# A change to a kernel

A Trainium2 kernel in Tile. Each change is traced through the code before it is run; then its result is given, and at the end why.

## The inputs

From the reference program:

~~~python
D_MODEL = 1024
BATCH = 1
SEQ = 512
DEPTH = 1
CHUNK = 64
N_HEADS_A = 4
HEAD_DIM_A = 64
WIDTH_A = N_HEADS_A * 2 * HEAD_DIM_A
Q_BLOCK = 128
N_HEADS_B = 8
HEAD_DIM_B = 64
WIDTH_B = N_HEADS_B * HEAD_DIM_B
N_PREV_CHUNKS = 8
REL_CLIP = 128
IN_COLS = 3 * WIDTH_A + 3 * WIDTH_B + 2 * D_MODEL
N_EXPERTS = 32
TOP_K = 4
D_FF = 1024
SWIGLU_ALPHA = 1.702
SWIGLU_LIMIT = 7.0
EXPERT_BLOCK = 128
DEEPNORM_ALPHA = (2 * DEPTH) ** 0.25
DEEPNORM_BETA = (8 * DEPTH) ** -0.25
LN_EPS = 1e-5
HEAD_DIM = D_MODEL // 16
NSA_HEADS = 6
NSA_KV_GROUPS = 2
NSA_HPG = NSA_HEADS // NSA_KV_GROUPS
CMP_BLOCK = 32
CMP_STRIDE = 16
CMP_HIDDEN = 2 * HEAD_DIM
SLC_BLOCK = 64
SLC_TOPN = 16
WINDOW = 512
NSA_QBLOCK = 64
FORCE_BONUS = 1000.0
NEG_BIG = -1e30
LB_FLOOR = 1e-30
SB_HEADS = 4
SB_QBLOCK = 128
HG_HEADS = 6
HG_KDIM = HEAD_DIM
HG_VDIM = HEAD_DIM
HG_CHUNK = 64
NUM_BUCKETS = 32
MAX_DISTANCE = 128
D_NSA = NSA_HEADS * HEAD_DIM
D_KV = NSA_KV_GROUPS * HEAD_DIM
D_SB = SB_HEADS * HEAD_DIM
def setup_inputs(seed=0):
    out = dict(first_inputs(seed))
    for name, value in second_inputs(seed + 1).items():
        if name != "x":
            out[name + "_2"] = value
    return out
def setup_inputs(seed=0):
    import zlib
    import numpy as np
    out = dict(_drawn_inputs(seed))
    spreads = {}
    factors = {'b_gate': 8.0,
     'lambda_q1': 24.477,
     'lambda_k1': 3.869,
     'lambda_q2': 4.906,
     'lambda_k2': 6.718,
     'subln_w': 5.452,
     'rel_bias': 8.0,
     'w_branch_b': 3.459,
     'b_router': 8.0,
     'b_exp_in': 8.0,
     'b_exp_out': 8.0,
     'cmp_pos_2': 8.0,
     'w_ck1_2': 5.547,
     'w_ck2_2': 5.529,
     'hg_norm_w_2': 5.943,
     'rel_bias_2': 5.089,
     'ln_b_2': 2.667}
    for name, (base, spread) in spreads.items():
        noise = np.random.default_rng([zlib.crc32(name.encode()), seed]).standard_normal(out[name].shape)
        drawn = base * np.exp(spread * noise) if base else spread * noise
        out[name] = jnp.asarray(drawn.astype(out[name].dtype))
    for name, factor in factors.items():
        out[name] = (out[name] * factor).astype(out[name].dtype)
    return out
~~~

## The kernel

This version passes the check below. Parts that the changes do not touch are left out, as marked.

~~~python
from contextlib import ExitStack, contextmanager
import numpy as np
import concourse.bacc as bacc
import concourse.bass as bass
import concourse.mybir as mybir
import concourse.tile as tile
from concourse._compat import with_exitstack
from concourse.bass_utils import run_bass_kernel_spmd
F32 = mybir.dt.float32
FR = mybir.dt.float32r
BF = mybir.dt.bfloat16
I32 = mybir.dt.int32
U32 = mybir.dt.uint32
AF = mybir.ActivationFunctionType
OP = mybir.AluOpType
AX = mybir.AxisListType
NEG = -1.0e30
ALPHA = 2.0 ** 0.25
NS, NH = 17, 10
LL = 4, 3
CE = 24
LP = 1
SM = 4
XO = "g0123"
MA, ME, MP, MV = 8, 14, 24, 34
HO, HI = 6, 3
W2 = 25
L2 = 1, 1
WC = 3
PV = (0,)
YS = ()
QT = "S"
MB = 0
SE = 12
PG = ()
FI = -1
RP = 1
HP = 50
F1, F2, F3 = "svpbqc", "h", "z"
WS, WN, WZ = 34, 78, 50
ZO = 3, 0, 1, 4, 2
FL, FS, FB = 9, 2, 0
AE = 29
RQ, LQ, S2 = 0, 0, 1
PO = (0, 1, 8, 12)
HK = (4, 5)
GE = 2
NL = "aAzZxyvw"
CH = "zZ"
P2 = 0
PB = 0
LE = 1
PS = (3,)
HF = 160
GX = 10
OL, OS, OL2, OS2, OE = 1, 1, 6, 0, 20
PK = [(k, i) for k in range(3) for i in range(4) if k < 2 or i]
GMAX = 7.0 * (1.0 + float(np.tanh(7.0 * 0.851)))
def f(ap):
    return ap.bitcast(F32)
def mix_in(main, fill, nm, nf):
    i = j = 0
    for _ in main:
        i += 1
        while j * nm < i * nf:
            j += 1
            if next(fill, 1):
                break
    for _ in fill:
        pass
def weave(*gs):
    gs = [[0.0, 1.0 / n, g] for g, n in gs]
    while gs:
        x = min(gs, key=lambda x: x[0])
        x[0] += x[1]
        if next(x[2], 1):
            gs.remove(x)
        else:
            yield
class K:
    def __init__(self, tc, ctx, a, out, dbg):
        self.tc, self.nc, self.a, self.out, self.dbg = tc, tc.nc, a, out, dbg
        E = ctx.enter_context
        self.const = E(tc.tile_pool(name="const", bufs=1))
        self.S = E(tc.tile_pool(name="S", bufs=NS))
        self.W = E(tc.tile_pool(name="W", bufs=2))
        self.P = E(tc.tile_pool(name="P", bufs=2, space=bass.MemoryType.PSUM))
        self.D = E(tc.tile_pool(name="D", bufs=1, space=bass.MemoryType.DRAM))
        self.n = self.nsc = 0
        self.ws_init()
    def uid(self, s):
        self.n += 1
        return f"{s}_{self.n}"
    def slot(self, shape, dt=FR, name="s", tag=None):
        small = tag == "H" if tag else int(np.prod(shape[1:])) <= 1024
        return self.S.tile(shape, dt, name=self.uid(name), tag="H" if small else "S", bufs=NH if small else NS)
    def ps(self, shape, tag, bufs):
        return self.P.tile(shape, F32, name=self.uid(tag), tag=tag, bufs=bufs)
    def mm(self, shape=(128, 512)):
        return self.ps(list(shape), "mm", 4)
    def tp(self, shape=(128, 4, 128)):
        return self.ps(list(shape), "tp", 2)
    def sc(self, shape=(128, 512)):
        return self.ps(list(shape), "sc", 2)
    def scm(self):
        self.nsc += 1
        return self.mm() if SM and self.nsc % SM == 0 else self.sc()
    def w(self, shape, dt, tag, bufs=2):
        return self.W.tile(shape, dt, name=self.uid(tag), tag=tag, bufs=bufs)
    def mm3(self, out, l, r, start, stop, **kw):
        (lh, ll), (rh, rl) = l, r
        mm = self.nc.tensor.matmul
        mm(out, lh, rh, start=start, stop=False, **kw)
        mm(out, lh, rl, start=False, stop=False, **kw)
        return mm(out, ll, rh, start=False, stop=stop, **kw)
    def mm3s(self, ops, start, stop):
        for x, y in ((0, 0), (0, 1), (1, 0)):
            for out, l, r in ops:
                self.nc.tensor.matmul(out, l[x], r[y], start=start and x == y, stop=stop and x == 1)
    def split(self, src, hi, lo, scale=1.0, eng=None):
        nc = self.nc
        h = nc.scalar.activation(hi, src, AF.Copy, scale=scale)
        if scale == 1.0:
            l = (eng or nc.vector).tensor_tensor(lo, src, f(hi), op=OP.subtract)
        else:
            l = nc.vector.scalar_tensor_tensor(lo, src, scale, f(hi), op0=OP.mult, op1=OP.subtract)
        return h, l
    @contextmanager
    def behind(self, *ins):
        here = self.nc.cur_bb.bb.instructions
        with ExitStack() as st:
            for i in ins:
                if i is not None and any(x is i.ins for x in here):
                    st.enter_context(self.tc.issue_after(i.ins))
            yield
    def ws_init(self):
        self.plan, self.raws, self.ready = [], [], []
        self.ws_ld = self.ws_sp = self.ws_used = 0
        self.last_hi = self.last_lo = None
        self.look_l, self.look_s = 2, 1
        self.ws_cap = self.moe_at = 1 << 30
    def ws_add(self, shape, *pieces, joint=False, extra=False):
        self.plan.append((shape, pieces, joint, extra))
    def ws_cols(self, w, c0, n):
        w3 = w.rearrange("(k p) c -> p k c", p=128)[:, :, c0:c0 + n]
        self.ws_add([128, w3.shape[1], n], (lambda r: r, w3))
    def ws_wide(self, w, c0):
        w3 = w.rearrange("(k p) c -> p k c", p=128)
        for x in range(2):
            self.ws_add([128, 4, 512], (lambda r: r, w3[:, 4 * x:4 * x + 4, c0:c0 + 512]))
    def mm_wide(self, ps, l, w, c=0, n=512):
        for k in range(8):
            self.mm3(ps, l(k), (w[k // 4][0][:, k % 4, c:c + n], w[k // 4][1][:, k % 4, c:c + n]), k == 0, k == 7)
# ... lines 154 to 176 left out
    def ws_get(self):
        i = self.ws_used
        self.ws_used += 1
        self.ws_pump(i + 1 + self.look_s + self.look_l, i + 1 + self.look_s)
        r = self.ready[i]
        self.ready[i] = None
        return r
    def gb(self, g, b):
        t = self.slot([128, 2, 1024], F32, "gb")
        for i, n in enumerate((g, b)):
            ap = self.a[n]
            self.nc.sync.dma_start(t[:, i, :], bass.AP(tensor=ap.tensor, offset=ap.offset, ap=[[0, 128], [1, 1024]]))
        return t[:, 0, :], t[:, 1, :]
    def consts(self):
        nc, c = self.nc, self.const
        t = self.w([128, 512], I32, "s")
        nc.gpsimd.iota(t[:, :128], pattern=[[1, 128]], base=0, channel_multiplier=-1)
        self.ident = c.tile([128, 128], F32, name="ident")
        nc.vector.tensor_scalar(self.ident, t[:, :128], 0.0, None, op0=OP.is_equal)
        self.ones = c.tile([128, 128], F32, name="ones")
        nc.vector.memset(self.ones, 1.0)
        self.eps = c.tile([128, 1], F32, name="eps")
        nc.vector.memset(self.eps, 1e-5)
        self.mhalf = c.tile([128, 8], F32, name="mhalf")
        nc.vector.memset(self.mhalf, -0.5)
    def dists(self):
        nc = self.nc
        self.dist = self.slot([128, 512], F32, "dist")
        t2 = self.w([128, 512], I32, "s")
        nc.gpsimd.iota(t2, pattern=[[1, 512]], base=-384, channel_multiplier=-1)
        nc.scalar.activation(self.dist, t2, AF.Abs)
# ... lines 208 to 226 left out
        for i, sl in enumerate(sls):
# ... lines 228 to 230 left out
    def transp(self, src, i, hi, lo):
        nc = self.nc
        for g in range(2):
            tp = self.tp()
            for k in range(4):
                nc.tensor.transpose(tp[:, k, :], src[:, (4 * g + k) * 128:(4 * g + k + 1) * 128], self.ident)
            self.split(tp, hi[g][:, :, i * 128:(i + 1) * 128], lo[g][:, :, i * 128:(i + 1) * 128])
    def block1(self):
# ... lines 239 to 242 left out
        xT = [xs[i // 2][:, i % 2, :] for i in range(4)]
# ... lines 244 to 251 left out
        def gate_cols(n):
            jj, t, x = n // 4, n // 2 % 2, n % 2
            self.ws_cols(w_in, 3072 + t * 1024 + jj * 256 + 128 * x, 128)
# ... lines 255 to 281 left out
        hd = self.D.tile([512, 1024], F32, name="hd")
# ... lines 283 to 290 left out
        def proj_t(ps, w, c):
            for k in range(8):
                self.mm3(ps, (w[0][:, k, c:c + 128], w[1][:, k, c:c + 128]), rt(k), k == 0, k == 7)
                yield
# ... lines 295 to 328 left out
        def scores(qk, i, biases):
            kl = (i + 1) * 128
            sc = [self.sc() for _ in range(2)]
            q = slice(i * 128, i * 128 + 128)
            ps = [slice(0, 64), slice(64, 128)]
            self.mm3s([(sc[s][:, :kl], (qk[p, 0, 0, q], qk[p, 0, 1, q]), (qk[p, 1, 0, :kl], qk[p, 1, 1, :kl]))
                       for s, p in enumerate(ps)], True, True)
            return [self.softmax_exp(sc[s], kl, biases[s][:, 512 - kl:]) for s in range(2)]
# ... lines 337 to 345 left out
            def finish(i, p0):
                self.pT(p0, i, aT[:, i, :])
                yield
                self.pv(o, i, lambda kt: vt[:, kt, vc], aT[:, i, :])
# ... lines 350 to 388 left out
            def finish(i, ps):
                for s, p0 in enumerate(ps):
                    self.pT(p0, i, aTs[s][:, i, :])
                yield
                self.pv2(o, i, lambda s, kt: vt[:, kt, vc[s]], lambda s: aTs[s][:, i, :])
                yield
                yield
# ... lines 396 to 411 left out
        def gate(n):
            jj, t, x = n // 4, n // 2 % 2, n % 2
            if n % 4 == 0:
                gts[jj] = self.slot([128, 2, 2, 512], F32, "gt")
            ps = self.mm()
            yield from proj_t(ps, self.ws_get(), 0)
            j = 8 * t + 2 * jj + x
            nc.scalar.activation(gts[jj][:, t, x, :], ps, AF.Tanh, scale=0.5, bias=hbg[:, j:j + 1])
        mTh = [self.slot([128, 4, 512], FR, "mTh") for _ in range(2)]
        mTl = [self.slot([128, 4, 512], FR, "mTl") for _ in range(2)]
        def branch(hf):
            for q in range(4):
# ... lines 424 to 428 left out
                for t in range(2):
                    ps = self.mm()
                    for k in range(4):
                        cs = slice(q % 2 * 128, q % 2 * 128 + 128)
                        self.mm3(ps, (wts[t][0][:, k, cs], wts[t][1][:, k, cs]),
                                 (outT[t][0][k], outT[t][1][k]), k == 0, k == 3)
# ... lines 435 to 440 left out
        def fill(u):
            if u < 7:
                yield from unit_proj(u + 1)
            for n in range(u, GX if u == 7 else u + 1):
                yield from gate(n)
        first = unit_proj(0)
        for i in range(4):
            h = self.slot([128, 1024], F32, "h4")
            with tc.high_priority(HP):
                self.ln(xT[i], g, b, h, "p", LP)
                self.transp(h, i, hTh, hTl)
            if i == FI:
# ... lines 453 to 460 left out
        lam4 = self.slot([128, 4, 64], F32, "lam4")
        for j, n in enumerate(("lambda_q1", "lambda_k1", "lambda_q2", "lambda_k2")):
            nc.scalar.dma_start(lam4[:, j, :], bass.AP(tensor=a[n].tensor, offset=a[n].offset, ap=[[0, 128], [1, 64]]))
        sub = c.tile([128, 1], F32, name="sub")
        nc.scalar.dma_start(sub, a["subln_w"].rearrange("(p o) -> p o", o=1))
        bgate = c.tile([128, 16], F32, name="bgate")
        nc.scalar.dma_start(bgate, a["b_gate"])
        lamj = self.w([128, 512], F32, "s")[:, :64]
        lams = c.tile([128, 4], F32, name="lams")
# ... lines 470 to 473 left out
        nlam = c.tile([128, 1], F32, name="nlam")
        nc.vector.scalar_tensor_tensor(nlam, lams[:, 1:2], -0.2, lams[:, 0:1], op0=OP.add, op1=OP.subtract)
        nc.vector.tensor_scalar(sub, sub, 0.8, None, op0=OP.mult)
        hbg = c.tile([128, 16], F32, name="hbg")
        nc.vector.tensor_scalar(hbg, bgate, 0.5, None, op0=OP.mult)
        for u in range(8):
            if u == 2:
                rbd = self.D.tile([128, 8, 384], F32, name="rbd")
                nrb0 = c.tile([128, 8], F32, name="nrb0")
                for hf in range(2):
                    rb = self.slot([128, 4, 384], F32, "rb")
                    nc.scalar.dma_start(rb[:, :, 127:384],
                                        bass.AP(tensor=a["rel_bias"].tensor, offset=a["rel_bias"].offset + hf * 4 * 257,
                                                ap=[[0, 128], [257, 4], [1, 257]]))
                    nc.vector.tensor_copy(rb[:, :, 0:127], rb[:, :, 127:128].to_broadcast([128, 4, 127]))
                    nc.vector.tensor_scalar(rb, rb, -1.0, None, op0=OP.mult)
                    nc.gpsimd.dma_start(rbd[:, 4 * hf:4 * hf + 4, :], rb)
# ... lines 491 to 518 left out
        h1d = self.D.tile([512, 1024], F32, name="h1d")
        self.h1d = h1d
        def sink(i, h1):
            if not S2:
                yield
            tk = slice(128 * i, 128 * i + 128)
            nc.scalar.dma_start(h1d[tk, :], h1)
            if self.dbg == "h1":
                nc.sync.dma_start(self.out[tk, :], h1)
            self.route_t(i, h1)
            if S2:
                yield
            self.route(i)
# ... lines 532 to 536 left out
        def w_in(e):
            for k in range(8):
                n = 1024 if e == 0 and k in HK else 2048
                for c in range(0, 2048, n):
                    self.ws_add([128, n], (lambda r: r, a["w_exp_in"][e, k * 128:(k + 1) * 128, c:c + n]),
                                extra=n == 1024)
        def w_out(e):
            for k in range(4):
                self.ws_add([128, 2, 1024], (lambda r: r, a["w_exp_out"][e, k * 256:(k + 1) * 256, :]
                                             .rearrange("(p k) c -> p k c", k=2)))
# ... lines 547 to 553 left out
    def moe_consts(self):
# ... lines 555 to 557 left out
        self.br = c.tile([128, 32], F32, name="br")
        ap = a["b_router"]
        nc.scalar.dma_start(self.br, bass.AP(tensor=ap.tensor, offset=ap.offset, ap=[[0, 128], [1, 32]]))
        it = self.w([128, 512], I32, "s")
        nc.gpsimd.iota(it[:, :128], pattern=[[1, 128]], base=1, channel_multiplier=0)
        self.iota1 = c.tile([128, 128], F32, name="iota1")
        nc.vector.tensor_copy(self.iota1, it[:, :128])
        self.iota32 = c.tile([128, 32], F32, name="iota32")
        nc.vector.tensor_scalar(self.iota32, self.iota1[:, :32], -1.0, None, op0=OP.add)
        it = self.w([128, 512], I32, "s")
        nc.gpsimd.iota(it[:, :128], pattern=[[1, 128]], base=0, channel_multiplier=-1)
        self.tri = c.tile([128, 128], BF, name="tri")
        nc.vector.tensor_scalar(self.tri, it[:, :128], 0.0, None, op0=OP.is_gt)
        self.onesb = c.tile([128, 128], BF, name="onesb")
        nc.vector.memset(self.onesb, 1.0)
        self.pidx = c.tile([128, 1], F32, name="pidx")
        nc.vector.tensor_scalar(self.pidx, it[:, 0:1], -1.0, None, op0=OP.mult)
        self.pbig = c.tile([128, 1], F32, name="pbig")
        nc.vector.tensor_scalar(self.pbig, self.pidx, 4096.0, None, op0=OP.add)
        self.pidx1 = c.tile([128, 1], F32, name="pidx1")
        nc.vector.tensor_scalar(self.pidx1, self.pidx, 1.0, None, op0=OP.add)
        e64 = c.tile([128, 32], FR, name="e64")
        nc.gpsimd.memset(f(e64), 0.0)
        for i in range(2):
            sl = slice(32 * i, 32 * i + 32)
            nc.vector.tensor_copy(e64[sl, :], self.ident[sl, sl])
        self.e64 = e64
        self.selb = c.tile([128, 4, 32], BF, name="selb")
        self.posm = c.tile([128, 4, 32], F32, name="posm")
        self.V = c.tile([128, 4, 32, 6], BF, name="V")
        for i in range(4):
            nc.vector.memset(self.V[:, i, :, 1], 128.0 * i - 4096.0)
        self.m6 = c.tile([128, 6], F32, name="m6")
        nc.vector.memset(self.m6, 1.0)
        nc.vector.memset(self.m6[:, 3:4], 0.0)
        self.gate_in, self.hx = {}, {}
        self.G = c.tile([128, 4, 32], F32, name="G")
        self.ybuf = self.D.tile([2048, 1024], F32, name="ybuf")
        self.identb = c.tile([128, 128], BF, name="identb")
        nc.vector.tensor_copy(self.identb, self.ident)
    def oh4(self, ixf):
        oh = self.w([128, 4, 32], F32, "oh4", 1)
        self.nc.vector.tensor_tensor(oh, self.iota32[:, None, :].to_broadcast([128, 4, 32]),
                                     ixf[:, :, None].to_broadcast([128, 4, 32]), op=OP.is_equal)
        return oh
    def route_t(self, i, h1):
        nc = self.nc
        hx = self.hx[i] = self.slot([128, 8, 128], F32, "hx")
        for g in range(2):
            tp = self.tp()
            for k in range(4):
                nc.tensor.transpose(tp[:, k, :], h1[:, (4 * g + k) * 128:(4 * g + k + 1) * 128], self.ident)
            nc.scalar.copy(hx[:, 4 * g:4 * g + 4, :], tp)
    def route(self, i):
        nc, hx = self.nc, self.hx.pop(i)
        ps = self.sc()
# ... lines 614 to 624 left out
        sel = self.w([128, 32], F32, "sel")
        nc.vector.tensor_reduce(out=sel, in_=oh.rearrange("p j e -> p e j"), axis=AX.X, op=OP.add)
        nc.vector.tensor_copy(self.selb[:, i, :], sel)
        pp = self.sc()
# ... lines 629 to 631 left out
        cs = self.w([128, 32], F32, "cs")
        nc.vector.tensor_tensor_scan(cs, sel, self.iota32[:, 0:1].to_broadcast([128, 32]), 0.0, op0=OP.add, op1=OP.add)
        nc.vector.tensor_scalar(self.V[:, i, :, 2], cs, -1.0, 512.0, op0=OP.add, op1=OP.mult)
        nc.vector.tensor_scalar(self.V[:, i, :, 0], self.posm[:, i, :], -1.0, self.pidx1, op0=OP.mult, op1=OP.add)
        self.gate_in[i] = mx, ixf
    def gates_of(self, i):
        nc = self.nc
        mx, ixf = self.gate_in.pop(i)
        nm = self.w([128, 1], F32, "nm")
        nc.vector.tensor_scalar(nm, mx[:, 0:1], -1.0, None, op0=OP.mult)
        g4 = self.w([128, 4], F32, "g4")
        sm = self.w([128, 1], F32, "gsm")
        nc.scalar.activation(g4, mx[:, 0:4], AF.Exp, bias=nm, accum_out=sm)
        nc.vector.reciprocal(sm, sm)
        nc.vector.tensor_scalar(g4, g4, sm, None, op0=OP.mult)
        oh = self.oh4(ixf)
        nc.vector.tensor_tensor(oh, oh, g4[:, :, None].to_broadcast([128, 4, 32]), op=OP.mult)
        nc.vector.tensor_reduce(out=self.G[:, i, :], in_=oh.rearrange("p j e -> p e j"), axis=AX.X, op=OP.add)
        self.split3(self.G[:, i, :], self.V[:, i, :, 3:6])
    def split3(self, src, dst):
        nc = self.nc
        r = self.w([128, 32], F32, "sp3")[:, :src.shape[1]]
        nc.vector.tensor_copy(dst[:, :, 0], src)
        nc.vector.tensor_tensor(r, src, dst[:, :, 0], op=OP.subtract)
        nc.vector.tensor_copy(dst[:, :, 1], r)
        nc.vector.tensor_tensor(dst[:, :, 2], r, dst[:, :, 1], op=OP.subtract)
    def moe_bias(self):
        nc, a = self.nc, self.a
        self.bin = self.slot([128, 2048], FR, "bin")
        nc.gpsimd.memset(f(self.bin[64:128, :]), 0.0)
        for c in range(2):
            sl = slice(1024 * c, 1024 * c + 1024)
            raw = self.slot([64, 1024], F32, "braw")
            for i in range(2):
                nc.gpsimd.dma_start(raw[32 * i:32 * i + 32, :], a["b_exp_in"][:, sl])
            nc.scalar.activation(self.bin[:64, sl], raw, AF.Copy)
            nc.vector.tensor_tensor(raw[32:64, :], raw[32:64, :], f(self.bin[32:64, sl]), op=OP.subtract)
            nc.scalar.activation(self.bin[32:64, sl], raw[32:64, :], AF.Copy)
    def moe_xg(self):
        xg = self.slot([128, 2, 1024], F32, "xg")
        self.xg = [xg[:, i, :] for i in range(2)]
        for x in self.xg:
            self.nc.gpsimd.memset(x, 0.0)
    def plane_zero(self):
        nc = self.nc
        z = self.slot([128, 1024], F32, "z0")
        nc.gpsimd.memset(z, 0.0)
        for i in range(4):
            nc.scalar.dma_start(self.ybuf[1536 + 128 * i:1664 + 128 * i, :], z)
    def acc_load(self):
        nc = self.nc
        self.acc = [self.slot([128, 2, 1024], F32, "acc") for _ in range(2)]
        bout = self.slot([32, 1024], F32, "bout")
        nc.gpsimd.dma_start(bout, self.a["b_exp_out"])
        for i in range(4):
            nc.gpsimd.dma_start(self.acc[i // 2][:, i % 2, :], self.h1d[128 * i:128 * i + 128, :])
        return bout
    def acc_bias(self, bout):
        nc = self.nc
        for i in range(4):
# ... lines 692 to 695 left out
            for n in range(2):
                pb = self.sc()
                nsl = slice(512 * n, 512 * n + 512)
                nc.tensor.matmul(pb, gT, bout[:, nsl], start=True, stop=True)
                av = self.acc[i // 2][:, i % 2, nsl]
                nc.vector.scalar_tensor_tensor(av, av, ALPHA, pb, op0=OP.mult, op1=OP.add)
    def onehot(self, e):
        oh = self.w([128, 4, 128], BF, "oh", 1)
        self.nc.vector.tensor_tensor(oh, self.iota1[:, None, :].to_broadcast([128, 4, 128]),
                                     self.posm[:, :, e:e + 1].to_broadcast([128, 4, 128]), op=OP.is_equal)
        return oh
    def moe_index(self, e, gates=True):
        oh, V = self.onehot(e), [self.V[:, i, e, :] for i in range(4)]
        if not gates:
            return self.slots_of(oh, V), None
        nc = self.nc
        ps = self.tp()
# ... lines 713 to 719 left out
    def slots_of(self, oh, V):
        nc = self.nc
        ps = self.tp()
        for i in range(4):
            nc.tensor.matmul(ps[:, 0, :3], oh[:, i, :], V[i][:, 0:3], start=i == 0, stop=i == 3)
        ixf = self.w([128, 2], F32, "sxf")
        nc.vector.tensor_reduce(out=ixf[:, 1:2], in_=ps[:, 0, 0:3], axis=AX.X, op=OP.add)
        nc.vector.tensor_reduce(out=ixf[:, 0:1], in_=ps[:, 0, 0:2], axis=AX.X, op=OP.add)
        ix = self.w([128, 2], I32, "sx", 6)
        nc.vector.tensor_scalar(ix, ixf, self.pbig, None, op0=OP.add)
        return ix.bitcast(U32)
    def gates_at(self, oh, V):
        nc = self.nc
        ps = self.tp()
        for i in range(4):
            nc.tensor.matmul(ps[:, 0, :3], oh[:, i, :], V[i][:, 3:6], start=i == 0, stop=i == 3)
        g = self.w([128, 1], F32, "sg", 4)
        nc.vector.tensor_reduce(out=g, in_=ps[:, 0, 0:3], axis=AX.X, op=OP.add)
        return g
    def moe_gather(self, e, ix):
        nc = self.nc
        xg = self.xg[e % 2]
        nc.gpsimd.indirect_dma_start(out=xg, out_offset=None, in_=self.h1d[:, :],
                                     in_offset=bass.IndirectOffsetOnAxis(ap=ix[:, 0:1], axis=0),
                                     bounds_check=511, oob_is_err=False)
        return xg
    def t128(self, src, scale=1.0):
        xT = [self.slot([128, 8, 128], FR, "xT") for _ in range(2)]
        for _ in self.t128_in(xT, src, scale):
            pass
        return xT
    def t128_in(self, xT, src, scale=1.0, pairs=False):
        nc = self.nc
        for g in range(2):
            tp = self.tp()
            for k in range(4):
                c0 = k // 2 * 256 + k % 2
                nc.tensor.transpose(tp[:, k, :], src[g][:, c0:c0 + 255:2] if pairs else src[g][:, k * 128:(k + 1) * 128],
                                    self.ident)
            ks = slice(4 * g, 4 * g + 4)
            self.split(tp, xT[0][:, ks, :], xT[1][:, ks, :], scale)
            yield
    def moe_h(self, xT, ones, brow, get, hb=None, beside=None):
        nc = self.nc
        hb = hb or [self.mm() for _ in range(4)]
        for n in range(4):
            nc.tensor.matmul(hb[n], ones, brow[:, n * 512:(n + 1) * 512], start=True, stop=False)
        k = n = 0
        while k < 8:
            wh, wl = get()
            for c in range(0, wh.shape[1], 512):
                at = self.mm3(hb[n], (xT[0][:, k, :], xT[1][:, k, :]), (wh[:, c:c + 512], wl[:, c:c + 512]), False, k == 7)
                k, n = k + n // 3, (n + 1) % 4
                if beside and n == 0 and k < 8:
                    with self.tc.issue_after(at.ins):
                        next(beside, 0)
        for _ in beside or ():
            pass
        return hb
    def swiglu(self, hb):
        nc = self.nc
        r = []
        for n in range(2):
            t = self.w([128, 512], F32, "s", 2)
            u = self.w([128, 512], F32, "p", 4)
            with self.behind(self.last_hi):
                nc.scalar.activation(t, hb[n], AF.Tanh, scale=0.851)
                nc.scalar.activation(u, hb[2 + n], AF.Identity, bias=1.0)
            nc.vector.scalar_tensor_tensor(t, t, 1.0, hb[n], op0=OP.add, op1=OP.mult)
            nc.vector.tensor_scalar(u, u, 8.0, -6.0, op0=OP.min, op1=OP.max)
            nc.vector.scalar_tensor_tensor(u, t, GMAX, u, op0=OP.min, op1=OP.mult)
            r.append(u)
        return r
    def moe_y(self, aT, get, bank=None):
        yb = [(bank or self.sc)() for _ in range(2)]
        k = n = 0
        while k < 8:
            wh, wl = get()
            if len(wh.shape) == 3:
                wh, wl = (x.rearrange("p k c -> p (k c)") for x in (wh, wl))
            for c in range(0, wh.shape[1], 512):
                self.mm3(yb[n], (aT[0][:, k, :], aT[1][:, k, :]), (wh[:, c:c + 512], wl[:, c:c + 512]), k == 0, k == 7)
                k, n = k + n, 1 - n
        return yb
    def y_out(self, yb, ix, g):
        nc = self.nc
        y = self.slot([128, 1024], F32, "h4")
        with self.behind(self.last_hi):
            for n in range(2):
                nc.scalar.activation(y[:, n * 512:n * 512 + 512], yb[n], AF.Copy, scale=g)
        self.moe_scatter(y, ix)
    def moe_scatter(self, y, ix):
        self.nc.gpsimd.indirect_dma_start(out=self.ybuf[:, :], out_offset=bass.IndirectOffsetOnAxis(ap=ix[:, 1:2], axis=0),
                                          in_=y, in_offset=None, bounds_check=2047, oob_is_err=False)
    def plane(self, k):
        r = []
        for i in range(4):
            n = 2 if k in PS else 1
            if i % n == 0:
                yp = self.slot([128, n, 1024], F32, "yp")
                r0 = k * 512 + i * 128
                (self.nc.sync if k in YS else self.nc.gpsimd).dma_start(yp, self.ybuf[r0:r0 + 128 * n, :].rearrange("(i p) c -> p i c", p=128))
            r.append(yp[:, i % n, :])
        return k, r
    def combine(self, k, yp, tiles=range(4)):
        for i in tiles:
            av = self.acc[i // 2][:, i % 2, :]
            (self.nc.gpsimd if (k, i) in PK else self.nc.vector).tensor_tensor(av, av, yp[i], op=OP.add)
    def count(self):
# ... lines 829 to 832 left out
        self.xb = xb = c.tile([128, 32], F32, name="xb")
# ... lines 834 to 836 left out
        self.nx = c.tile([128, 2], F32, name="nx")
        nc.vector.tensor_reduce(out=self.nx[:, 0:1], in_=xb, axis=AX.X, op=OP.add)
        nxi = c.tile([128, 2], I32, name="nxi")
        nc.vector.tensor_copy(nxi[:, 0:1], self.nx[:, 0:1])
        self.nxi = nxi
    def overflow(self, free):
        nc, a = self.nc, self.a
        n = nc.values_load(self.nxi[0:1, 0:1], min_val=0, max_val=16)
        with self.tc.If(n > 0):
            with self.tc.For_i(0, n, 1) as j:
                t = self.slot([128, 256], F32, "ovf")
                jf, ef, bf, ecol = (t[:, x:x + 1] for x in range(4))
                cum, le, oe = t[:, 32:64], t[:, 64:96], t[:, 96:128]
                nc.vector.tensor_copy(jf, self.iota32[:, bass.ds(j, 1)])
                nc.vector.tensor_tensor_scan(cum, self.xb, self.iota32[:, 0:1].to_broadcast([128, 32]), 0.0, op0=OP.add, op1=OP.add)
                nc.vector.tensor_scalar(le, cum, jf, None, op0=OP.is_le)
                nc.vector.tensor_reduce(out=ef, in_=le, axis=AX.X, op=OP.add)
                nc.vector.tensor_tensor(le, le, self.xb, op=OP.mult)
                nc.vector.tensor_reduce(out=bf, in_=le, axis=AX.X, op=OP.add)
                nc.vector.tensor_tensor(bf, jf, bf, op=OP.subtract)
                nc.vector.tensor_scalar(bf, bf, 1.0, 128.0, op0=OP.add, op1=OP.mult)
                ei = self.w([128, 1], I32, "ovi", 1)
                nc.vector.tensor_copy(ei, ef)
                er = nc.sync.value_load(ei[0:1, 0:1], min_val=0, max_val=31)
                nc.vector.tensor_scalar(oe, self.iota32, ef, None, op0=OP.is_equal)
                pr = t[:, 128:256].rearrange("p (i e) -> p i e", i=4)
                pos = t[:, 4:8]
                oeb = oe[:, None, :].to_broadcast([128, 4, 32])
                nc.vector.tensor_tensor(pr, self.posm, oeb, op=OP.mult)
                nc.vector.tensor_reduce(out=pos, in_=pr, axis=AX.X, op=OP.add)
                nc.vector.tensor_scalar(pos, pos, bf, None, op0=OP.subtract)
                oh = self.w([128, 4, 128], BF, "oh", 1)
                nc.vector.tensor_tensor(oh, self.iota1[:, None, :].to_broadcast([128, 4, 128]),
                                        pos[:, :, None].to_broadcast([128, 4, 128]), op=OP.is_equal)
                V = self.w([128, 4, 6], BF, "ovV", 1)
                nc.vector.tensor_copy(V, self.V[:, :, 0, :])
                nc.vector.tensor_scalar(V[:, :, 0], pos, -1.0, self.pidx1, op0=OP.mult, op1=OP.add)
                nc.vector.tensor_tensor(pr, self.V[:, :, :, 2], oeb, op=OP.mult)
                nc.vector.tensor_reduce(out=t[:, 8:12], in_=pr, axis=AX.X, op=OP.add)
                nc.vector.tensor_copy(V[:, :, 2], t[:, 8:12])
                nc.vector.tensor_tensor(pr, self.G, oeb, op=OP.mult)
                nc.vector.tensor_reduce(out=t[:, 12:16], in_=pr, axis=AX.X, op=OP.add)
                self.split3(t[:, 12:16], V[:, :, 3:6])
                ix = self.slots_of(oh, [V[:, i, :] for i in range(4)])
                g = self.gates_at(oh, [V[:, i, :] for i in range(4)])
                x = self.moe_gather(free, ix)
                xT = self.t128([x[:, :512], x[:, 512:]])
                nc.vector.tensor_scalar(ecol, self.pidx, 32.0, -32.0, op0=OP.is_ge, op1=OP.mult)
                nc.vector.tensor_tensor(ecol, ecol, self.pidx, op=OP.add)
                e64 = self.w([64, 2], FR, "ove", 1)
                nc.vector.tensor_scalar(e64[:, 0:1], ecol[:64, :], ef[:64, :], None, op0=OP.is_equal)
                w1 = a["w_exp_in"][bass.ds(er, 1)].rearrange("o (k p) c -> p (o k) c", p=128)
                w2 = a["w_exp_out"][bass.ds(er, 1)].rearrange("o (k p) c -> p (o k) c", p=128)
                it = iter([w[:, k, c:c + 512] for w in (w1, w2) for k in range(8) for c in range(0, w.shape[2], 512)])
                def get():
                    raw, hi, lo = self.w([128, 512], F32, "bias", 3), self.w([128, 512], FR, "p", 4), self.w([128, 512], FR, "p", 4)
                    nc.sync.dma_start(raw, next(it))
                    self.split(raw, hi, lo)
                    return hi, lo
                hb = self.moe_h(xT, e64[:, 0:1].to_broadcast([64, 128]), self.bin[:64, :], get)
                aT = self.t128(self.swiglu(hb), 0.5)
                self.y_out(self.moe_y(aT, get), ix, g)
    def moe(self):
        nc = self.nc
        self.look_l, self.look_s = LL
        self.ws_cap = self.moe_end
        if MB == 1:
            self.moe_bias()
        self.ws_pump(self.ws_used + FL, self.ws_used + FS)
        if MB == 2:
            self.moe_bias()
        self.moe_xg()
        ix, xg, xT, gs = {}, {}, {}, {}
        for e in range(2):
            with self.tc.high_priority(RQ if e == 0 else 0):
                ix[e], _ = self.moe_index(e, False)
                xg[e] = self.moe_gather(e, ix[e])
            if FB == e:
                self.tc.no_sync_barrier()
        x0 = xg.pop(0)
        xT[0] = self.t128([x0[:, :512], x0[:, 512:]])
        aT = r = None
        def y(e):
            self.y_out(self.moe_y(aT, self.ws_get, self.mm if e == 0 else None), ix.pop(e), gs.pop(e))
        def gates():
            for i in range(4):
                self.gates_of(i)
            for x in range(3):
                gs[x] = self.gates_at(self.onehot(x), [self.V[:, i, x, :] for i in range(4)])
        def beside(e):
            nonlocal aT
            if e == 0:
                yield
            elif r is not None:
                aT = [self.slot([128, 8, 128], FR, "xT") for _ in range(2)]
                yield from self.t128_in(aT, r, 0.5, True)
            if e < 31:
                x = xg.pop(e + 1)
                xT[e + 1] = [self.slot([128, 8, 128], FR, "xT") for _ in range(2)]
                yield from self.t128_in(xT[e + 1], [x[:, :512], x[:, 512:]])
        for e in range(32):
            if e == OE:
# ... lines 939 to 954 left out
            if e == 31:
# ... lines 956 to 958 left out
                for i in range(4):
                    nc.tensor.matmul(tp[:, i, :], oh[:, i, :], self.identb, start=True, stop=True)
                ohT = self.slot([128, 512], FR, "ohT")
                nc.scalar.copy(ohT, tp.rearrange("p i t -> p (i t)"))
                pl = [self.plane(1)]
                y(30)
                late = [self.plane(k) for k in (2, 3)[:P2]]
            hb = self.moe_h(xT.pop(e), self.e64[:, e:e + 1].to_broadcast([128, 128]), self.bin, self.ws_get,
                            [x() for x in (self.sc, self.mm) * 2] if e == 1 else None, beside(e))
            if e == AE + 1:
# ... lines 969 to 971 left out
            if e == 0 and GE == 1:
                gates()
            r = self.swiglu(hb)
            if e == 0 and GE == 2:
                gates()
            if 0 < e < 31:
                y(e - 1)
            if e in (OE - 1, 30, 31):
                aT = [self.slot([128, 8, 128], FR, "xT") for _ in range(2)]
                for _ in self.t128_in(aT, r, 0.5, True):
                    pass
                r = None
# ... lines 984 to 994 left out
        if not PB & 1:
            self.combine(*pl[0])
        yt = self.slot([128, 2, 1024], FR, "yt")
        for n in range(2):
            nsl = slice(512 * n, 512 * n + 512)
            self.split(yb[n], yt[:, 0, nsl], yt[:, 1, nsl])
        def last(i):
            if i > 1 or not PB & 2 << i:
                self.combine(*pl[1], (i,))
            for n in range(2):
                nsl = slice(512 * n, 512 * n + 512)
                ps = self.mm()
                for x in range(2):
                    nc.tensor.matmul(ps, ohT[:, 128 * i:128 * i + 128], yt[:, x, nsl], start=x == 0, stop=x == 1)
                av = self.acc[i // 2][:, i % 2, nsl]
                nc.vector.scalar_tensor_tensor(av, ps, self.G[:, i, 31:32], av, op0=OP.mult, op1=OP.add)
        self.moe_last = last
    def softmax_exp(self, sc, kl, bias):
        nc = self.nc
        s = self.w([128, 512], F32, "s", 2)
        mn = self.w([128, 1], F32, "mn", 4)
        nc.vector.tensor_tensor_reduce(s[:, :kl], sc[:, :kl], bias, op0=OP.add, op1=OP.min, scale=1.0, scalar=3e38,
                                       accum_out=mn)
        p = self.w([128, 512], F32, "p", 4)
        sm = self.w([128, 1], F32, "sm", 6)
        nc.scalar.activation(p[:, :kl], s[:, :kl], AF.Exp, scale=-1.0, bias=mn, accum_out=sm)
        return p, sm
    def pT(self, p, i, aT):
        tp = self.tp()
        for kt in range(i + 1):
            self.nc.tensor.transpose(tp[:, kt, :], p[:, kt * 128:(kt + 1) * 128], self.ident)
        kl = 128 * i + 128
        self.nc.scalar.copy(aT[:, :kl], tp.rearrange("p k t -> p (k t)")[:, :kl])
    def pv(self, o, i, v, aT, start=True, stop=True):
        for kt in range(i + 1):
            self.nc.tensor.matmul(o[:, i * 128:(i + 1) * 128], v(kt), aT[:, kt * 128:(kt + 1) * 128],
                                  start=start and kt == 0, stop=stop and kt == i)
    def pv2(self, o, i, v, aT, start=True, stop=True):
        for kt in range(i + 1):
            for s in range(2):
                self.nc.tensor.matmul(o[64 * s:64 * s + 64, i * 128:(i + 1) * 128], v(s, kt), aT(s)[:, kt * 128:(kt + 1) * 128],
                                      start=start and kt == 0, stop=stop and kt == i)
    def block2_plan(self):
        w, a = self.a["w_in_2"], self.a
        c0 = 0
        for n in [512] + [128] * 10 + [256, 128, 18] + [128] * 7 + ["w_ck1_2", "w_cv1_2"] + [128] * 8:
            if isinstance(n, str):
                for x in range(2):
                    self.ws_add([128, 8, 128], (lambda r: r, a[n][1024 * x:1024 * x + 1024].rearrange("(k p) c -> p k c", p=128)),
                                joint=True)
            else:
                if n == 512:
# ... lines 1047 to 1052 left out
    def block2_load(self):
        nc, c, a = self.nc, self.const, self.a
        cs = self.slot([128, 512], F32, "cst")
        nc.gpsimd.dma_start(cs, a["cst"][:, 0:512])
        lb = c.tile([128, 6, 3], F32, name="lb")
        nc.gpsimd.dma_start(lb[:, 0, :], a["hg_lb_2"])
        self.hnw = c.tile([128, 3], F32, name="hnw")
        nc.gpsimd.dma_start(self.hnw, a["hg_norm_w_2"])
        return cs, lb
    def block2_consts(self, cs, lb):
        nc, c, a = self.nc, self.const, self.a
        self.tmask = c.tile([128, 6, 64], mybir.dt.uint8, name="tmask")
        nc.vector.tensor_copy(self.tmask.rearrange("p a b -> p (a b)"), cs[:, :384])
        self.triI = c.tile([128, 128], F32, name="triI")
        nc.vector.tensor_copy(self.triI, cs[:, 384:512])
        tt, ts = nc.vector.tensor_tensor, nc.vector.tensor_scalar
        tt(lb[:, 1, :], lb[:, 0, :], lb[:, 0, :], op=OP.subtract)
        nc.scalar.activation(lb[:, 1, :], lb[:, 1, :], AF.Exp)
        nc.vector.reciprocal(lb[:, 2, :], lb[:, 1, :])
        tt(lb[:, 1, :], lb[:, 1, :], lb[:, 2, :], op=OP.mult)
        tt(lb[:, 1, :], lb[:, 1, :], lb[:, 1, :], op=OP.subtract)
        ts(lb[:, 2, :], lb[:, 1, :], 1e-30, None, op0=OP.max)
        ts(lb[:, 4, :], lb[:, 1, :], -1.0, 1.0, op0=OP.mult, op1=OP.add)
        nc.scalar.activation(lb[:, 5, :], lb[:, 4, :], AF.Ln)
        self.lb = lb
    def block2_bias(self):
# ... lines 1079 to 1084 left out
        self.t5d = self.D.tile([128, 6, 384], F32, name="t5d")
        self.t5f = c.tile([128, 6], F32, name="t5f")
# ... lines 1087 to 1104 left out
    def block2(self):
        nc, a = self.nc, self.a
        TT, TS, STT, ACT = nc.vector.tensor_tensor, nc.vector.tensor_scalar, nc.vector.scalar_tensor_tensor, nc.scalar.activation
# ... lines 1108 to 1113 left out
        x2d = self.D.tile([512, 1024], F32, name="x2d")
# ... lines 1115 to 1119 left out
        T = {}
        def hv_proj(i, w):
            ps = self.mm()
            self.mm_wide(ps, lambda k: rtt(k, i), w)
            nc.scalar.copy(T["hv"][:, i, :], ps)
# ... lines 1125 to 1140 left out
        def proj_t(n=128):
            w = self.ws_get()
            ps = self.mm()
            for k in range(8):
                self.mm3(ps[:n], (w[0][:, k, :], w[1][:, k, :]), rt(k), k == 0, k == 7)
                yield
            self.pj = ps
        def P_fq(j):
            T["hj", j] = self.slot([128, 4, 512], F32, "hj")
            yield from proj_t()
            nc.vector.tensor_copy(T["hj", j][:, 0, :], self.pj)
            yield from proj_t()
            nc.scalar.copy(T["hj", j][:, 1, :], self.pj)
# ... lines 1154 to 1193 left out
        def P_blocks():
# ... lines 1195 to 1197 left out
            for t in range(2):
                yield from proj_t()
                Yr = self.slot([128, 16, 2, 32], F32, "Yr")
                Y = self.slot([128, 16, 2, 64], FR, "Y")
# ... lines 1202 to 1259 left out
        def P_nq():
            nq = self.slot([128, 2, 2, 512], FR, "nq")
            T["nq"] = [nq[:, 0], nq[:, 1], self.slot([128, 2, 512], FR, "nq")]
            for j in range(3):
                yield from proj_t()
                self.split(self.pj, T["nq"][j][:, 0, :], T["nq"][j][:, 1, :], scale=-0.125)
        def silu(dst):
            t = self.w([128, 512], F32, "s", 2)
            ACT(t, self.pj, AF.Tanh, scale=0.5)
            STT(dst, t, 1.0, self.pj, op0=OP.add, op1=OP.mult)
        mT = {}
        def mslot(j):
            q = j // 4
            if q not in mT:
                mT[q] = self.slot([128, 4, 512], FR, "mTh"), self.slot([128, 4, 512], FR, "mTl")
            return mT[q][0][:, j % 4, :], mT[q][1][:, j % 4, :]
        def P_zh():
            for j in range(3):
                yield from proj_t()
                z = self.slot([128, 512], F32, "z")
                silu(z)
                tp = self.tp()
                for c in range(4):
                    nc.tensor.transpose(tp[:, c, :], T["ho"][:, j, 128 * c:128 * c + 128], self.ident)
                t = self.w([128, 512], F32, "p", 4)
                STT(t, tp.rearrange("p c t -> p (c t)"), self.hnw[:, j:j + 1], z, op0=OP.mult, op1=OP.mult)
                self.split(t, *mslot(5 + j), scale=0.5)
        def P_z():
            z4, z1 = self.slot([128, 4, 512], F32, "z4"), self.slot([128, 512], F32, "z1")
            z = [z4[:, x, :] for x in range(4)] + [z1]
            for x, j in enumerate(ZO):
                yield from proj_t()
                silu(z[x])
                T["z", j] = z[x]
        def mix(j, o):
            while ("z", j) not in T:
                yield
            t = self.w([128, 512], F32, "p", 4)
            TT(t, T["z", j], o, op=OP.mult)
            self.split(t, *mslot(j), scale=0.5)
        lb = self.lb
        hps = slice(0, 64), slice(64, 128)
        def hgrn_in(j):
# ... lines 1303 to 1312 left out
            B = f_
# ... lines 1314 to 1337 left out
        def hgrn_tree(j):
            S4, B, q, key, att = T["hg", j]
            for lv in range(6):
                half = 2 << lv
                L = S4[:, 2 + lv % 2, :]
# ... lines 1343 to 1345 left out
                R = Bv[:, :, 0, half - 1:half].to_broadcast([128, 4 * nb, half])
# ... lines 1347 to 1350 left out
                Q = T["Q"][:, lv % 2]
# ... lines 1352 to 1364 left out
        def hgrn_out(j):
            S4, B, q, key, att = T.pop(("hg", j))
            QK = self.slot([128, 2, 512], F32, "hw")
# ... lines 1368 to 1374 left out
            D = self.w([128, 4], F32, "hD")
# ... lines 1376 to 1383 left out
            S = self.w([128, 128], F32, "hS", 2)
# ... lines 1385 to 1387 left out
            for c in range(4):
                cs = slice(128 * c, 128 * c + 128)
                if c < 3:
                    U = self.sc()
# ... lines 1392 to 1414 left out
        def hgrn():
            T["ho"] = self.slot([128, 3, 512], F32, "ho")
            T["Q"] = self.slot([128, 2, 2, 256], F32, "hq", QT)
            nc.gpsimd.memset(T["Q"], 0.0)
            for j in range(5):
                yield from weave(*[(g(x), n) for g, x, n in ((hgrn_out, j - 2, HO), (hgrn_tree, j - 1, 12), (hgrn_in, j, HI))
                                   if 0 <= x < 3])
        def stick():
            c0 = (0, 0, 384, 640)
            def pair():
                return self.slot([128, 2, 512], F32, "sa"), self.slot([128, 2, 768], F32, "sb")
            def at(p, kt, x=slice(None)):
                return p[kt > 0][:, x, c0[kt]:c0[kt] + 512 - 128 * kt]
            for j in range(2):
# ... lines 1429 to 1519 left out
                def finish(i, br, ps):
                    aT = self.slot([128, 2, 512], F32, "aT")
                    for s, p0 in enumerate(ps):
                        self.pT(p0, i, aT[:, s, :])
                    yield
                    self.pv2(o, i, lambda s, kt: T["v"][:, br, kt, 64 * s:64 * s + 64], lambda s: aT[:, s, :],
                             False, br == 1 and i == 3)
                    yield
                    yield
# ... lines 1529 to 1552 left out
        def chain(*gs):
            for x in gs:
                yield from x
        for _ in P_fq(0):
            pass
        def bias():
            self.block2_bias()
            yield
        def some(g, n):
            for _ in range(n):
                if next(g, 1):
                    break
                yield
# ... lines 1566 to 1579 left out
        def sink(i, y):
            q = 512 if i == 3 else 1024
            for c in range(0, 1024, q):
                (nc.scalar if c else nc.sync).dma_start(self.out[128 * i:128 * i + 128, c:c + q], y[:, c:c + q])
            yield
# ... lines 1585 to 1620 left out
def tile_kernel(ctx: ExitStack, tc: tile.TileContext, a, out, dbg=None):
    k = K(tc, ctx, a, out, dbg)
    k.block1()
    if dbg not in ("attn", "merged", "h1"):
        k.moe()
        k.block2()
# ... lines 1627 to 1638 left out
    def pair(c0):
        return [c0 + 64 * h + d for h in (0, 3, 1, 4, 2, 5) for d in range(64)]
    def span(c0, n):
        return list(range(c0, c0 + n))
# ... lines 1643 to 1671 left out
def build(arrs, out_shape=(512, 1024), dbg=None):
    nc = bacc.Bacc("TRN2", target_bir_lowering=False, num_devices=1)
    aps = {}
    for n, v in arrs.items():
        aps[n] = nc.dram_tensor(f"in_{n}_dram", v.shape, mybir.dt.from_np(v.dtype), kind="ExternalInput").ap()
    o = nc.dram_tensor("out_0_dram", out_shape, F32, kind="ExternalOutput").ap()
    with tile.TileContext(nc) as tc:
        tile_kernel(tc, aps, o, dbg)
    return nc
def kernel(**inputs):
    arrs = lay_out(inputs)
    nc = build(arrs)
    r = run_bass_kernel_spmd(nc, [{f"in_{n}_dram": v for n, v in arrs.items()}], core_ids=[0])
    return r.results[0]["out_0_dram"].reshape(1, 512, 1024)
~~~

## The check

Each version is built for the chip and then run in the instruction-level simulator with its race detector on. The run must end, and the outputs must be finite and agree with the reference within bounds. A version can fail by a data race, a semaphore race, a deadlock, NaN or inf, wrong values, a read of memory that it has not written, or a refusal by the build. The simulator fills memory that was never written with NaN and refuses most reads of bytes that still belong to an earlier tile. Tile gives a tile its slot at its first write; tiles of one tag take their slots in the order in which the code first writes them, while other ready work may be reordered; a deadlock over slots is found when the kernel is built.

## Change 1, to the kernel above

~~~diff
--- before.py
+++ after.py
@@ -577,8 +577,7 @@
         self.pidx1 = c.tile([128, 1], F32, name="pidx1")
         nc.vector.tensor_scalar(self.pidx1, self.pidx, 1.0, None, op0=OP.add)
         e64 = c.tile([128, 32], FR, name="e64")
-        nc.gpsimd.memset(f(e64), 0.0)
-        for i in range(2):
+        for i in range(4):
             sl = slice(32 * i, 32 * i + 32)
             nc.vector.tensor_copy(e64[sl, :], self.ident[sl, sl])
         self.e64 = e64
@@ -657,16 +656,15 @@
         nc.vector.tensor_tensor(dst[:, :, 2], r, dst[:, :, 1], op=OP.subtract)
     def moe_bias(self):
         nc, a = self.nc, self.a
-        self.bin = self.slot([128, 2048], FR, "bin")
-        nc.gpsimd.memset(f(self.bin[64:128, :]), 0.0)
-        for c in range(2):
-            sl = slice(1024 * c, 1024 * c + 1024)
-            raw = self.slot([64, 1024], F32, "braw")
-            for i in range(2):
-                nc.gpsimd.dma_start(raw[32 * i:32 * i + 32, :], a["b_exp_in"][:, sl])
-            nc.scalar.activation(self.bin[:64, sl], raw, AF.Copy)
-            nc.vector.tensor_tensor(raw[32:64, :], raw[32:64, :], f(self.bin[32:64, sl]), op=OP.subtract)
-            nc.scalar.activation(self.bin[32:64, sl], raw[32:64, :], AF.Copy)
+        self.bin = self.slot([128, 1024], FR, "bin")
+        raw = self.slot([128, 1024], F32, "braw")
+        for i in range(4):
+            nc.gpsimd.dma_start(raw[32 * i:32 * i + 32, :], a["b_exp_in"][:, i // 2 * 1024:i // 2 * 1024 + 1024])
+        nc.scalar.activation(self.bin, raw, AF.Copy)
+        for i in (1, 3):
+            ps = slice(32 * i, 32 * i + 32)
+            nc.vector.tensor_tensor(raw[ps, :], raw[ps, :], f(self.bin[ps, :]), op=OP.subtract)
+            nc.scalar.activation(self.bin[ps, :], raw[ps, :], AF.Copy)
     def moe_xg(self):
         xg = self.slot([128, 2, 1024], F32, "xg")
         self.xg = [xg[:, i, :] for i in range(2)]
@@ -762,8 +760,9 @@
     def moe_h(self, xT, ones, brow, get, hb=None, beside=None):
         nc = self.nc
         hb = hb or [self.mm() for _ in range(4)]
-        for n in range(4):
-            nc.tensor.matmul(hb[n], ones, brow[:, n * 512:(n + 1) * 512], start=True, stop=False)
+        for n in range(2):
+            for x, hp in enumerate((slice(0, 64), slice(64, 128))):
+                nc.tensor.matmul(hb[n + 2 * x], ones[hp, :], brow[hp, n * 512:(n + 1) * 512], start=True, stop=False)
         k = n = 0
         while k < 8:
             wh, wl = get()
@@ -881,10 +880,10 @@
                 g = self.gates_at(oh, [V[:, i, :] for i in range(4)])
                 x = self.moe_gather(free, ix)
                 xT = self.t128([x[:, :512], x[:, 512:]])
-                nc.vector.tensor_scalar(ecol, self.pidx, 32.0, -32.0, op0=OP.is_ge, op1=OP.mult)
-                nc.vector.tensor_tensor(ecol, ecol, self.pidx, op=OP.add)
-                e64 = self.w([64, 2], FR, "ove", 1)
-                nc.vector.tensor_scalar(e64[:, 0:1], ecol[:64, :], ef[:64, :], None, op0=OP.is_equal)
+                nc.vector.tensor_tensor(oe, oe, f(self.e64), op=OP.mult)
+                nc.vector.tensor_reduce(out=ecol, in_=oe, axis=AX.X, op=OP.add)
+                e64 = self.w([128, 2], FR, "ove", 1)
+                nc.vector.tensor_copy(e64[:, 0:1], ecol)
                 w1 = a["w_exp_in"][bass.ds(er, 1)].rearrange("o (k p) c -> p (o k) c", p=128)
                 w2 = a["w_exp_out"][bass.ds(er, 1)].rearrange("o (k p) c -> p (o k) c", p=128)
                 it = iter([w[:, k, c:c + 512] for w in (w1, w2) for k in range(8) for c in range(0, w.shape[2], 512)])
@@ -893,7 +892,7 @@
                     nc.sync.dma_start(raw, next(it))
                     self.split(raw, hi, lo)
                     return hi, lo
-                hb = self.moe_h(xT, e64[:, 0:1].to_broadcast([64, 128]), self.bin[:64, :], get)
+                hb = self.moe_h(xT, e64[:, 0:1].to_broadcast([128, 128]), self.bin, get)
                 aT = self.t128(self.swiglu(hb), 0.5)
                 self.y_out(self.moe_y(aT, get), ix, g)
     def moe(self):
~~~

### Trace

1. Diff, in order.
 - moe_consts: `e64` [128,32] FR loses its memset; the identity copy loop runs over 4 quadrants, not 2.
 - moe_bias: `bin` goes from [128,2048] to [128,1024], so its pool tag can change; one `braw` [128,1024] replaces two [64,1024]; four DMAs, one full activation, corrections at partitions 32 and 96.
 - moe_h: four bias matmuls with K=128 become four with K=64, on partitions 0–63 and 64–127, issued into hb[0], hb[2], hb[1], hb[3].
 - overflow: `ecol` is computed from `oe * e64`; tile "ove" is [128,2], copied from `ecol`.
 - overflow call: `ones` broadcasts to [128,128] and the whole `self.bin` is passed.

2. Is every byte of `e64` written? For i = 0..3, `sl` is 0:32, 32:64, 64:96, 96:128, and `e64[sl, :]` takes `self.ident[sl, sl]`, a 32×32 identity. All 128 partitions × 32 columns are written, so e64[p,e] = 1 exactly where p mod 32 = e. Source and destination share a start quadrant. The copy writes dtype FR, and 0 and 1 are exact. The removed memset was a Pool write to the same tile; the copies now have no earlier writer to follow. Nothing remains unwritten.

3. Contents of `bin`. i=0 and i=1 load columns 0:1024 into partitions 0–31 and 32–63; i=2 and i=3 load columns 1024:2048 into 64–95 and 96–127. `nc.scalar.activation(self.bin, raw, AF.Copy)` writes the rounded value on all 128 partitions. For i=1, `raw[32:64]` becomes raw minus rounded, then `bin[32:64]` takes it; for i=3 the same on 96:128. Each of these reads what the preceding statement wrote, and Tile tracks tile accesses and orders ScalarE, VectorE and ScalarE again. The two VectorE inputs both start at 32, or both at 96, so the quadrant hang that the Trainium skill describes on its VectorE page does not arise. Result: hi and lo of the first half below partition 64, of the second half above it. Every byte of [128,1024] is written before a matmul reads it.

4. Do the matmuls pick the right columns? n=0,x=0: hb[0], bin[0:64, 0:512], bias columns 0–511. n=0,x=1: hb[2], bin[64:128, 0:512], bias columns 1024–1535. n=1,x=0: hb[1], columns 512–1023. n=1,x=1: hb[3], columns 1536–2047. The old target was n*512 for bank n; all four agree. `ones[hp,:]` is column e of e64 broadcast over 128 outputs: in partitions 0–63 it is one at e and 32+e, giving hi + lo; in 64–127 at 64+e and 96+e. The bias sum is unchanged in value.

5. Could the two row tiles collide in PSUM? The skill's TensorE tiling text lets K=64 matmuls at rows 0 and 64 run concurrently, and its PSUM page warns that different row tiles must not write one bank together. Neighbours write hb[0], hb[2], hb[1], hb[3]: four separate tiles, and a PSUM tile is padded to a bank. Each is [128,512] F32, 2048 bytes, one full bank. The next writer of hb[0] is an mm3 with K=128, which occupies both row halves, and matmuls start and complete in program order. The pair in question therefore never shares a bank. Each bank has exactly one start=True, followed by start False from mm3, so no accumulation bit is cleared midway.

6. Order of first writes by tag. With the default, all four are "mm" with 4 buffers; writing 0,2,1,3 only permutes slots. At e=1 the list is sc, mm, sc, mm: sc tiles are hb[0], hb[2], written first; mm tiles are hb[1], hb[3]. swiglu(0) reads hb[0], hb[2], then hb[1], hb[3], so releases come in that order as well. No bank is waited for by its own reader.

7. Overflow. `oe` is is_equal(iota32, ef), the same row on all partitions. Multiplying by `f(self.e64)` leaves one 1 at column ef where p mod 32 = ef; reduce-add gives ecol[p]. All earlier readers of `oe` through `oeb` come before the in-place product in code order, so Tile's tracking holds them. The new e64 column 0 is written on 128 partitions through FR; column 1 is neither written nor read. Local `e64` does not shadow `self.e64` before its use. `[:, 0:1].to_broadcast([128,128])` sliced by hp gives [64,128], legal at start partitions 0 and 64.

8. Slots: the serious question. `small` tests prod(shape[1:]) <= 1024. Old `bin` was 2048, tag S; new `bin` is 1024, tag H, held until expert 31. `braw` was H and stays H, two tiles becoming one. S (17) gains a free slot; H (10) loses one for the whole of moe. Both tags have fixed bufs, and the tile is 4 KiB as other H tiles are, so bytes do not grow.

9. Does H at 9 remaining stall? Middle expert: xT[e] 2, aT 2, xT[e+1] 2, a leftover h4 1: 7, with bin 8. At e=31: xT[31] 2, aT 2, ohT 1, plane(1) 4 (k=1 is not in PS, one tile each): 9, with bin 10. Then h4 in `y(30)` is an eleventh request, but its first write reads yb, produced by the moe_y matmuls that are the last readers of aT, so aT's 2 slots can be free by then. The plane tiles are read by combine, which waits on their loads and acc, not on h4.

10. Overflow in H: t 1, xT 2, then aT 2 after moe_h has consumed xT, then h4. The flush of aT at e = OE-1 suggests placement at OE; that call is unseen. With xT 2, aT 2 and bin 1 outside, t and xT make 8, and aT's request follows the matmuls that free xT.

11. Expert 0: `HK` pieces of [128,1024] probably draw on H as prefetched raws, 4 of them. With bin 1, xT[0] 2, xT[1] 2 that is 9, leaving one for a split. If a split needs two new tiles beside its raw, that would be a cycle; if the low part reuses the raw, one suffices. ws_pump and part of moe are left out, so this stays unresolved and cannot carry a verdict.

12. Weighing. Values, coverage, banks and operand starts close on printed lines. The riskiest new access is the pair of row-half matmuls, closed by `hb[n + 2 * x]` naming distinct banks. The remaining exposure is the move of `bin` to tag H, where the visible peaks reach but do not pass 10 and only the unseen prefetch could create a slot cycle. The forecast is a pass, with a build-time deadlock over H as the chief alternative.

Verdict before the run: it passes the check (chance of passing: 77 in 100).

### Result

The version deadlocked.

~~~text
DeadlockException: Deadlock detected!
Tile h4_762_3477 (needed by I-3486, InstTensorScalarPtr from kernel.py::222) is waiting for a slot of tag 'H' of pool 'S' (bufs=10); all of that tag's slots are held by bin_735_3294, hr_737_3306, hr_738_3307, hr_739_3308, hr_740_3309, raw_755_3439, raw_756_3441, raw_757_3443, raw_758_3445, wr_731_3247.
Tile bmv_789_3616 (needed by I-3617, InstBNStatsAggregate from kernel.py::215) is waiting for a slot of tag 'bmv' of pool 'W' (bufs=2); all of that tag's slots are held by bmv_764_3481, bmv_772_3534.
If the tiles on a line above must be live at the same time, raise bufs= for their tag or give some of them another tag.
  line 1682, in kernel: nc = build(arrs)
  line 1677, in build: with tile.TileContext(nc) as tc:
~~~

## Trying a fix

The first line of the message has h4_762_3477, needed by I-3486, waiting for a slot of tag 'H', whose 10 are held by bin_735, four hr, four raw and wr_731. Steps 8 and 12 saw that `bin` moves to H, but counted only the experts. The four raws agree with the 1024-column pieces that `HK = (4, 5)` adds for expert 0: 4 + 4 + 1 + 1 = 10. `self.slot([128, 1024], FR, "bin")` set this off, because `slot` sends 1024 elements to H; the old 2048 went to S. The later bmv_789 wait likely follows from the stalled norm. A repair can take the long-lived `bin` out of H. S already gave it one slot before the change, while a larger `NH` would cost another 4 KiB.

~~~diff
--- before.py
+++ after.py
@@ -657,5 +657,5 @@
     def moe_bias(self):
         nc, a = self.nc, self.a
-        self.bin = self.slot([128, 1024], FR, "bin")
+        self.bin = self.slot([128, 1024], FR, "bin", "S")
         raw = self.slot([128, 1024], F32, "braw")
         for i in range(4):
~~~

With tag S, `small` is False and `bin` takes one of the 17 S slots, as before the change. H gets back the slot that h4_762 lacks, and one `braw` replaces two. No pool grows. What remains is a second fault the build error hid: `bin` is now first written after its load, and the K=64 matmuls at partitions 0 and 64 have not yet run. Both look sound on the printed lines, so a pass is likely. Chance of passing: 88 in 100.

The patched version passed the check.

The run confirms that returning `bin` to S clears the deadlock, and that the half-height bias matmuls pass with it, though not on a chip. The patch cures the fault and gives up the S slot that the change had freed; a larger `NH` was not tried. "counted only the experts" is false: step 10 counted the overflow loop. That a norm stalls, and whose the raws are, rests on left-out lines.

## Why change 1 failed

Without a tag, `slot` chooses the pool's tag by `int(np.prod(shape[1:])) <= 1024`, so halving a tile's columns can move it to scarcer slots. The old width of 2048 kept `bin` out of "H". The names count calls of `uid`, and 735 precedes 762: `bin` is requested before the starved `h4`, likely while `block1` still normalises, and the bias matmuls of every expert read it until the last.

On a chip. The build stops while the instructions are being ordered, so no program exists and nothing reaches a chip.

The trace in hindsight. Step 8 found the move of `bin` to "H". Step 9 then tested the loss only against experts in the middle and at the end, step 10 against the overflow loop and step 11 against expert 0. None visited a normalisation before the experts, which is likely the moment that the message shows. The printed code showed that `block1` takes an `h4` from "H" beside a normalisation and that `route_t` takes `hx` there too, and that `HK = (4, 5)` makes four `[128, 1024]` raws, which step 11 counted. With `MB = 0` neither printed call of `moe_bias` in `moe` runs, so the call that counts is in lines left out; the trace never asked where it is, and step 8's "for the whole of moe" likely starts the life of `bin` too late.

Step 11 left its own cycle unresolved, yet step 12 forecast a pass. Step 12's "only the unseen prefetch could create a slot cycle" is false: besides the four raws, the message names `bin`, four `hr` and `wr_731` as holders, and the count of the trace has no place for `hr` or `wr`.

To carry over. When a tile's shape changes and its tag is chosen from the shape, work out the new tag and count that tag's live tiles over the tile's whole life, from its first write to its last use, prefetched tiles and those of the preceding phase included, rather than only in the loop that uses it.
